# A change to a kernel

A Trainium2 kernel in Tile for eight cores. Each change is traced through the code before it is run; then its result is given, and at the end why.

## The inputs

From the reference program:

~~~python
D_MODEL = 2048
BATCH = 1
SEQ = 512
DEPTH = 1
RNN_WIDTH = D_MODEL // 2
RNN_BLOCKS = 16
RNN_BLOCK_DIM = RNN_WIDTH // RNN_BLOCKS
CONV_WIDTH = 4
LRU_C = 8.0
N_HEADS = 8
HEAD_DIM = 128
ATTN_WIDTH = N_HEADS * HEAD_DIM
IDX_HEADS = 16
IDX_DIM = 64
INDEX_TOPK_MAX = 256
Q_BLOCK = 64
D_FF = 4 * D_MODEL
NORM_EPS = 1e-6
SPLITS = (RNN_WIDTH, RNN_WIDTH, ATTN_WIDTH, ATTN_WIDTH, ATTN_WIDTH,
          IDX_HEADS * IDX_DIM, IDX_DIM, IDX_HEADS, D_MODEL, D_MODEL)
D_IN = sum(SPLITS)
SPLIT_OFFSETS = tuple(int(o) for o in np.cumsum(SPLITS)[:-1])
kernel_name = 'hybrid_rglru_dsa_gated_block'
_drawn_inputs = setup_float32
def setup_float32(seed: int = 0) -> dict:
    key = jax.random.key(0)
    ks = jax.random.split(key, 20)
    f32 = jnp.float32
    def nrm(k, shape, fan_in):
        return jax.random.normal(k, shape, f32) * (fan_in ** -0.5)
    x = jax.random.normal(ks[0], (BATCH, SEQ, D_MODEL), f32)
    norm_mix_g = 1.0 + 0.02 * jax.random.normal(ks[1], (DEPTH, D_MODEL), f32)
    w_in = nrm(ks[2], (DEPTH, D_MODEL, D_IN), D_MODEL)
    conv_w = nrm(ks[3], (DEPTH, CONV_WIDTH, RNN_WIDTH), CONV_WIDTH)
    conv_b = 0.02 * jax.random.normal(ks[4], (DEPTH, RNN_WIDTH), f32)
    w_rg_r = nrm(ks[5], (DEPTH, RNN_BLOCKS, RNN_BLOCK_DIM, RNN_BLOCK_DIM), RNN_BLOCK_DIM)
    b_rg_r = 0.02 * jax.random.normal(ks[6], (DEPTH, RNN_WIDTH), f32)
    w_rg_i = nrm(ks[7], (DEPTH, RNN_BLOCKS, RNN_BLOCK_DIM, RNN_BLOCK_DIM), RNN_BLOCK_DIM)
    b_rg_i = 0.02 * jax.random.normal(ks[8], (DEPTH, RNN_WIDTH), f32)
    u = jax.random.uniform(ks[9], (DEPTH, RNN_WIDTH), f32, 0.9, 0.999)
    a0 = u ** (1.0 / LRU_C)
    lru_lambda = jnp.log(a0) - jnp.log1p(-a0)
    w_branch_rnn = nrm(ks[10], (DEPTH, RNN_WIDTH, D_MODEL), RNN_WIDTH)
    w_branch_attn = nrm(ks[11], (DEPTH, ATTN_WIDTH, D_MODEL), ATTN_WIDTH)
    w_out = nrm(ks[12], (DEPTH, D_MODEL, D_MODEL), D_MODEL)
    norm_mlp_g = 1.0 + 0.02 * jax.random.normal(ks[13], (DEPTH, D_MODEL), f32)
    w_mlp_up = nrm(ks[14], (DEPTH, D_MODEL, D_FF), D_MODEL)
    w_mlp_down = nrm(ks[15], (DEPTH, D_FF, D_MODEL), D_FF)
    norm_final_g = 1.0 + 0.02 * jax.random.normal(ks[16], (D_MODEL,), f32)
    return {'x': x, 'norm_mix_g': norm_mix_g, 'w_in': w_in, 'conv_w': conv_w,
            'conv_b': conv_b, 'w_rg_r': w_rg_r, 'b_rg_r': b_rg_r, 'w_rg_i': w_rg_i,
            'b_rg_i': b_rg_i, 'lru_lambda': lru_lambda, 'w_branch_rnn': w_branch_rnn,
            'w_branch_attn': w_branch_attn, 'w_out': w_out, 'norm_mlp_g': norm_mlp_g,
            'w_mlp_up': w_mlp_up, 'w_mlp_down': w_mlp_down, 'norm_final_g': norm_final_g}
def setup_float32(seed=0):
    import zlib
    import numpy as np
    out = dict(_drawn_inputs(seed))
    spreads = {}
    factors = {'b_rg_r': 48.384, 'b_rg_i': 36.994, 'norm_mlp_g': 3.154, 'norm_final_g': 8.465}
    for name, (base, spread) in spreads.items():
        noise = np.random.default_rng([zlib.crc32(name.encode()), seed]).standard_normal(out[name].shape)
        drawn = base * np.exp(spread * noise) if base else spread * noise
        out[name] = __import__('jax').numpy.asarray(drawn.astype(out[name].dtype))
    for name, factor in factors.items():
        out[name] = (out[name] * factor).astype(out[name].dtype)
    return out
def setup_inputs():
    return {k: jnp.asarray(v).astype(jnp.bfloat16) for k, v in setup_float32(0).items()}
~~~

## The kernel

This version passes the check below.

~~~python
import numpy as np
import ml_dtypes
import concourse.bass as bass
from concourse import mybir
BF = mybir.dt.bfloat16
F32 = mybir.dt.float32
ALU = mybir.AluOpType
ACTF = mybir.ActivationFunctionType
AX = mybir.AxisListType
ALL = ("core_a", "core_b", "hbm")
GROUPS = [list(range(8))]
S = 512
D = 2048
KD = 16
EPS = 1e-6
NEG = -1e30
BIG = 3e38
O_RX, O_RG, O_Q, O_K, O_V, O_IQ, O_IK = 0, 1024, 2048, 3072, 4096, 5120, 6144
O_GA, O_GB = 6224, 6224 + 2048
V_G, V_CW, V_CB, V_BR, V_BI, V_LAM, V_GM = 0, 16, 20, 21, 22, 23, 24
NV = 26
def input_shard_spec():
    return {
        "conv_w": (None, None, ALL),
        "conv_b": (None, ALL),
        "w_rg_r": (None, ALL, None, None),
        "b_rg_r": (None, ALL),
        "w_rg_i": (None, ALL, None, None),
        "b_rg_i": (None, ALL),
        "lru_lambda": (None, ALL),
        "w_branch_rnn": (None, None, ALL),
        "w_branch_attn": (None, None, ALL),
        "w_out": (None, None, ALL),
        "norm_mlp_g": (None, ALL),
        "w_mlp_up": (None, None, ALL),
        "w_mlp_down": (None, None, ALL),
        "norm_final_g": (ALL,),
    }
def _tables():
    bf = ml_dtypes.bfloat16
    p = np.arange(128)
    ident = (p[:, None] == p[None, :]).astype(np.float32)
    stack = (p[:, None] % 64 == np.arange(64)[None, :]).astype(np.float32)
    gsel = (p[:, None] // 8 == p[None, :] // 8).astype(np.float32)
    ones2 = np.zeros((128, 128), np.float32)
    ones2[:2] = 1.0
    const = np.concatenate([ident, NEG * ident, stack, gsel, ones2], axis=1).astype(bf)
    dyn = np.zeros((8, 128, 768), np.float32)
    for r in range(8):
        for half in range(2):
            key = half * 256 + np.arange(256)
            for i in range(64):
                dyn[r, half * 64 + i, :256] = np.where(key <= r * 64 + i, 0.0, NEG)
        slope = 2.0 ** -(r + 1.0)
        k = np.arange(512)
        dyn[r, 0, 256:] = slope * (k // 128) * 128
        dyn[r, 1, 256:] = slope * (k % 128)
    return const, dyn.astype(bf)
def kernel(tc, ins, outs):
    nc = tc.nc
    out = outs[0]
    const_np, dyn_np = _tables()
    const_d = nc.inline_tensor(const_np, name="const_tab")
    dyn_d = nc.inline_tensor(dyn_np, name="dyn_tab")
    w_in = ins["w_in"]
    sync_dep = mybir.DependencyInfo(mybir.DependencyClass.Sync, mybir.DependencyReason.DATA)
    def after(inst, prev):
        if prev is not None:
            tc.add_manual_dep(inst.ins, prev.ins.name, sync_dep, reason="load gating")
    from contextlib import ExitStack
    es = ExitStack()
    with es:
        P = es.enter_context(tc.tile_pool(name="sb", bufs=1))
        PS = es.enter_context(tc.tile_pool(name="ps", bufs=8, space=bass.MemoryType.PSUM))
        E = mybir.EngineType
        es.enter_context(tc.manual_schedule(engines={E.PE, E.Activation, E.DVE, E.Pool}))
        def ps_tile(shape, dt=F32):
            return PS.tile(shape, dt, name="bank", tag="bank")
        def T(name, shape, dt, tag=None, bufs=1):
            return P.tile(shape, dt, name=name, tag=tag or name, bufs=bufs)
        wsrc = w_in[0].rearrange("(k p) c -> p k c", p=128)
        cst = T("cst", [128, 576], BF)
        vec = T("vec", [32, 128], BF)
        w_ikw = T("w_ikw", [128, KD, 80], BF, tag="w8", bufs=2)
        nc.scalar.dma_start(out=cst[:, 0:128], in_=const_d[:, 0:128])
        nc.scalar.dma_start(out=vec[V_G:V_G + 16], in_=ins["norm_mix_g"][0].rearrange("(k p) -> k p", p=128))
        nc.scalar.dma_start(out=w_ikw[:, 0:8, :], in_=wsrc[:, 0:8, O_IK:O_IK + 80])
        pid_s = nc.sync.partition_id()
        xsrc = ins["x"][0].rearrange("(m p) c -> p m c", p=128)
        def load_win(name, off, gate=None):
            t = T(name, [128, KD, 128], BF, tag="w4", bufs=8)
            d = nc.sync.dma_start(out=t[:], in_=wsrc[:, :, bass.ds(pid_s * 128 + off, 128)])
            after(d, gate)
            return t
        def load_gate(name, off, gate=None):
            t = T(name, [128, KD, 256], BF, tag="w8", bufs=2)
            d = nc.sync.dma_start(out=t[:], in_=wsrc[:, :, bass.ds(pid_s * 256 + off, 256)])
            after(d, gate)
            return t
        xown = T("xown", [64, D], BF, tag="s4", bufs=2)
        nc.sync.dma_start(out=xown[:], in_=ins["x"][0, bass.ds(pid_s * 64, 64), :])
        nc.sync.dma_start(out=w_ikw[:, 8:16, :], in_=wsrc[:, 8:16, O_IK:O_IK + 80])
        w_iq = T("w_iq", [128, KD, 128], BF, tag="w4", bufs=8)
        iqsrc = wsrc[:, :, bass.ds(pid_s * 128 + O_IQ, 128)]
        nc.sync.dma_start(out=w_iq[:, 0:8, :], in_=iqsrc[:, 0:8, :])
        ident = cst[:, 0:128]
        negI = cst[:, 128:256]
        stackI = cst[:, 256:320]
        gsel_b = cst[:, 320:448]
        ones2 = cst[0:2, 448:576]
        eps_t = T("eps_t", [128, 1], F32)
        nc.gpsimd.memset(eps_t[:], EPS)
        bd = T("bd", [128, 2, 128], BF)
        nc.gpsimd.memset(bd[:], 0.0)
        ones_f = T("ones_f", [64, 128], F32)
        nc.gpsimd.memset(ones_f[:], 1.0)
        xraw = T("xraw", [128, 4, 8, 4, 64], BF, tag="big_x")
        iqG = T("iqG", [128, 8, 128], BF)
        ikG = T("ikG", [128, 2, S], BF)
        rbc = T("rbc", [128, S], F32)
        maskG = T("maskG", [128, 4, S], BF)
        cm1 = tc.collective(replica_groups=GROUPS, sems=9, shared_outs=[t[:] for t in [xraw, iqG, ikG, rbc, maskG]])
        cc = cm1.__enter__()
        nsem = [0]
        def send(dst, src, **kw):
            s = cc.sems[nsem[0]]
            nsem[0] += 1
            inc = cc.remote_dma_broadcast_einops(dst, src, remote_sem=s, **kw)
            return s, inc
        def recv(si, dst):
            cc.wait_inc(si[0], si[1], acquire=[dst])
        pre = T("w_up", [128, KD * 1024], BF, tag="w_up")
        wq_h = pre[:, 0:2048].rearrange("p (k f) -> p k f", k=KD)
        wq_l = pre[:, 2048:4096].rearrange("p (k f) -> p k f", k=KD)
        wk_h = pre[:, 4096:5376].rearrange("p (k f) -> p k f", k=KD)
        wk_l = pre[:, 5376:6656].rearrange("p (k f) -> p k f", k=KD)
        xoT = pre[:, 6656:7680].rearrange("p (k f) -> p k f", k=KD)
        pv = ps_tile([128, 32], BF)
        nc.tensor.transpose(pv[:, 0:16], vec[0:16, :], ident[0:16, 0:16])
        gcol = T("gcol", [128, 16], F32)
        nc.vector.tensor_copy(gcol[:], pv[:, 0:16])
        def split(w, hi, lo, n, engs):
            for j in range(0, KD, 4):
                gb = gcol[:, j:j + 4].unsqueeze(2).to_broadcast([128, 4, n])
                tmp = T("tmp", [128, 4, n], F32, tag="f32w", bufs=6)
                engs[j // 4].tensor_tensor(tmp[:], w[:, j:j + 4, :], gb, ALU.mult)
                nc.scalar.copy(hi[:, j:j + 4, :], tmp[:])
                yield lambda j=j, tmp=tmp: nc.vector.tensor_tensor(lo[:, j:j + 4, :], tmp[:], hi[:, j:j + 4, :], ALU.subtract)
        ik_gen = split(w_ikw, wk_h, wk_l, 80, [nc.vector] * 4)
        ik_lo = [next(ik_gen), next(ik_gen)]
        for b in range(4):
            pt = ps_tile([128, 4, 64], BF)
            for kk in range(4):
                k = b * 4 + kk
                i = nc.tensor.transpose(pt[:, kk, :], xown[:, k * 128:(k + 1) * 128], ident[0:64, 0:64])
            nc.vector.tensor_copy(xoT[:, b * 4:b * 4 + 4, :], pt[:])
            if b == 0:
                after(nc.sync.dma_start(out=w_iq[:, 8:16, :], in_=iqsrc[:, 8:16, :]), i)
            s = send(xraw[:, b].rearrange("p r k f -> p r (k f)"), xoT[:, b * 4:b * 4 + 4, :].rearrange("p k f -> p (k f)"),
                     repeat="R p f -> S p R f")
            recv(s, xraw[:, b].rearrange("p r k f -> p r (k f)"))
        ident_f = T("ident_f", [64, 64], F32)
        g_x = nc.gpsimd.tensor_copy(ident_f[:], ident[0:64, 0:64])
        w_rx = load_win("w_rx", O_RX, g_x)
        def xr(k):
            return xraw[:, k // 4, :, k % 4, :]
        ik_lo += list(ik_gen)
        iq_gen = split(w_iq, wq_h, wq_l, 128, [nc.vector, nc.gpsimd, nc.vector, nc.gpsimd])
        sso = T("sso", [64, 5], F32)
        def sumsq(b):
            jx = T("jx", [64, 1024], BF)
            nc.scalar.activation(jx[:], xown[:, b * 1024:(b + 1) * 1024], ACTF.Square, accum_out=sso[:, 3 + b:4 + b])
        ik_lo[0]()
        ik_lo[1]()
        iq_lo = [next(iq_gen)]
        ik_lo[2]()
        ik_lo[3]()
        iq_lo.append(next(iq_gen))
        iq_lo[0]()
        sumsq(0)
        iq_lo[1]()
        sumsq(1)
        ps_o = ps_tile([64, 80])
        for i in range(2 * KD):
            w, k = (wk_h if i < KD else wk_l), i % KD
            nc.tensor.matmul(ps_o[:], lhsT=xoT[:, k, :], rhs=w[:, k, :], start=(i == 0), stop=(i == 2 * KD - 1))
        xT = T("xT", [128, KD, S], BF, tag="big_xT")
        def scale_x(k):
            nc.vector.tensor_scalar(xT[:, k, :].rearrange("p (r f) -> p r f", r=8), xr(k), gcol[:, k:k + 1], None, ALU.mult)
        ps_iq = ps_tile([128, S])
        def iq_mm(ks):
            for w in (wq_h, wq_l):
                for k in ks:
                    i = nc.tensor.matmul(ps_iq[:], lhsT=w[:, k, :], rhs=xr(k), start=(w is wq_h and k == 0), stop=(w is wq_l and k == KD - 1))
            return i
        iq_mm(range(0, 4))
        iq_mm(range(4, 8))
        scale_x(0)
        nc.vector.tensor_tensor(sso[:, 0:1], sso[:, 3:4], sso[:, 4:5], ALU.add)
        nc.scalar.activation(sso[:, 1:2], sso[:, 0:1], ACTF.Sqrt, bias=eps_t[0:64, :], scale=1.0 / D)
        scale_x(1)
        iq_lo.append(next(iq_gen))
        nc.vector.reciprocal(sso[:, 2:3], sso[:, 1:2])
        ikr = T("ikr", [64, 2, 64], F32)
        nc.vector.tensor_scalar(ikr[:], ps_o[:, 0:64].unsqueeze(1).to_broadcast([64, 2, 64]), sso[:, 2:3], None, ALU.mult)
        iq_lo.append(next(iq_gen))
        dg = T("dg", [64, 64], F32)
        nc.gpsimd.tensor_scalar(dg[:], ident[0:64, 0:64], sso[:, 2:3], None, ALU.mult)
        iq_lo[2]()
        iq_lo[3]()
        ps_ik = ps_tile([128, 64])
        i_ik = nc.tensor.transpose(ps_ik[:], ikr.rearrange("p a f -> p (a f)"), ident_f[:])
        g_s = i_ik
        pb = ps_tile([128, 64])
        after(nc.sync.dma_start(out=cst[:, 128:576], in_=const_d[:, 128:576]), g_s)
        after(nc.sync.dma_start(out=vec[V_CW:V_CW + 4], in_=ins["conv_w"][0]), g_s)
        after(nc.sync.dma_start(out=vec[V_CB:V_CB + 1], in_=ins["conv_b"][:, :]), g_s)
        after(nc.sync.dma_start(out=vec[V_BR:V_BR + 1], in_=ins["b_rg_r"][:, :]), g_s)
        after(nc.sync.dma_start(out=vec[V_BI:V_BI + 1], in_=ins["b_rg_i"][:, :]), g_s)
        after(nc.sync.dma_start(out=vec[V_LAM:V_LAM + 1], in_=ins["lru_lambda"][:, :]), g_s)
        after(nc.sync.dma_start(out=vec[V_GM:V_GM + 2], in_=ins["norm_mlp_g"][0].rearrange("(k p) -> k p", p=128)), g_s)
        nc.tensor.matmul(pb[:], lhsT=ones_f[:], rhs=dg[:], start=True, stop=True)
        iq_mm(range(8, 12))
        ikT = T("ikT", [128, 2, 64], BF)
        nc.scalar.copy(ikT[:, 0, :], ps_ik[:])
        nc.vector.tensor_tensor(ikT[:, 1, :], ps_ik[:], ikT[:, 0, :], ALU.subtract)
        s_ik = send(ikG[:], ikT[:], repeat="R p t f -> S p t (R f)")
        recv(s_ik, ikG[:])
        rbo = T("rbo", [128, 64], F32)
        nc.scalar.copy(rbo[:], pb[:])
        rbv = rbc.rearrange("p (r f) -> p r f", r=8)
        s_rb = send(rbv, rbo[:], repeat="R p f -> S p R f")
        recv(s_rb, rbv)
        iwc = T("iwc", [128, 3, 8], F32)
        iw_v = ps_o[:, 64:80].rearrange("p (a b) -> p a b", b=2)
        nc.vector.tensor_copy(iwc[0:64, 0, :], iw_v[:, :, 0])
        nc.vector.tensor_copy(iwc[64:128, 0, :], iw_v[:, :, 1])
        nc.gpsimd.tensor_scalar(iwc[:, 1, :], iwc[:, 0, :], 0.0, 2.0, ALU.is_ge, ALU.mult)
        nc.gpsimd.tensor_scalar(iwc[:, 1, :], iwc[:, 1, :], -1.0, None, ALU.add)
        nc.gpsimd.tensor_tensor(iwc[:, 2, :], iwc[:, 0, :], iwc[:, 1, :], ALU.mult)
        for k in range(2, 8):
            scale_x(k)
        iq_mm(range(12, 16))
        for k in range(8, 10):
            scale_x(k)
        for k in range(10, 12):
            nc.scalar.activation(xT[:, k, :].rearrange("p (r f) -> p r f", r=8), xr(k), ACTF.Copy, scale=gcol[:, k:k + 1])
        iq_v = ps_iq.rearrange("p (s f) -> p s f", s=8)
        iqT = [T(f"iqT{h}", [128, 8, 64], BF) for h in range(2)]
        own, oth = [slice(0, 64), slice(64, 128)], [slice(64, 128), slice(0, 64)]
        for h in range(2):
            nc.scalar.copy(iqT[h][own[h]], iq_v[own[h]])
            i_q = nc.vector.tensor_tensor(iqT[h][oth[h]], iq_v[own[h]], iqT[h][own[h]], ALU.subtract)
            s_iq = send(iqG[:, :, h * 64:(h + 1) * 64], iqT[h].rearrange("p s f -> p (s f)"), rearrange="R p (S f) -> S p R f", sizes={"S": 8})
            recv(s_iq, iqG[:, :, h * 64:(h + 1) * 64])
            if h == 1:
                w_rg = load_win("w_rg", O_RG, i_q)
        for k in range(12, 16):
            scale_x(k)
        dynt = T("dynt", [128, 768], BF)
        nc.sync.dma_start(out=dynt[:], in_=dyn_d[bass.ds(pid_s, 1), :, :].rearrange("o p f -> p (o f)"))
        for i, wn in enumerate(["w_rg_r", "w_rg_i"]):
            for b in range(2):
                nc.sync.dma_start(out=bd[b * 64:(b + 1) * 64, i, b * 64:(b + 1) * 64], in_=ins[wn][0, b])
        iwd = T("iwd", [128, 8, 64], BF)
        for p in range(8):
            nc.gpsimd.tensor_scalar(iwd[:, p, :], stackI, iwc[:, 1, p:p + 1], None, ALU.mult)
        def proj(w, c0=0, ks=range(KD), ps=None):
            ps = ps or ps_tile([128, S])
            first = None
            for k in ks:
                i = nc.tensor.matmul(ps[:], lhsT=w[:, k, c0:c0 + 128], rhs=xT[:, k, :], start=(k == 0), stop=(k == KD - 1))
                first = first or i
            return ps, first
        pv2 = ps_tile([128, 32], BF)
        nc.tensor.transpose(pv2[:, 0:NV], vec[0:NV, :], ident[0:NV, 0:NV])
        vT = T("vT", [128, NV], F32)
        nc.scalar.copy(vT[:], pv2[:, 0:NV])
        cb = vT[:, V_CB:V_CB + 1]
        hb = T("hbias", [128, 2], F32)
        nc.gpsimd.tensor_scalar(hb[:], vT[:, V_BR:V_BI + 1], 0.5, None, ALU.mult)
        sp = T("sp", [128, 8], F32)
        lam = vT[:, V_LAM:V_LAM + 1]
        nc.gpsimd.tensor_scalar(sp[:, 0:1], lam, 0.0, -1.0, ALU.min, ALU.mult)
        nc.scalar.activation(sp[:, 1:2], lam, ACTF.Abs)
        nc.scalar.activation(sp[:, 2:3], sp[:, 1:2], ACTF.Exp, scale=-1.0)
        nc.scalar.activation(sp[:, 3:4], sp[:, 2:3], ACTF.Ln, bias=1.0)
        nc.gpsimd.tensor_tensor(sp[:, 4:5], sp[:, 0:1], sp[:, 3:4], ALU.add)
        c2 = T("c2", [128, 2], F32)
        nc.gpsimd.tensor_scalar(c2[:, 0:1], sp[:, 4:5], -4.0, None, ALU.mult)
        nc.gpsimd.tensor_scalar(c2[:, 1:2], sp[:, 4:5], -2.0, None, ALU.mult)
        ps_rx, g_rx = proj(w_rx)
        rx = T("rx", [128, 3 + S], F32)
        nc.gpsimd.memset(rx[:, 0:3], 0.0)
        nc.vector.tensor_tensor(rx[:, 3:3 + S], ps_rx[:], rbc[:], ALU.mult)
        ps_s = ps_tile([128, 256])
        rls = []
        def heads(p):
            for h in range(2):
                nc.tensor.matmul(ps_s[h * 64:(h + 1) * 64, :], lhsT=iwd[:, p, :], rhs=rls[p][:, h * 256:(h + 1) * 256],
                                 start=(p == 0), stop=(p == 7), skip_group_check=True)
        for p in range(8):
            ps_l = ps_tile([128, S])
            i = nc.tensor.matmul(ps_l[:], lhsT=iqG[:, p, :], rhs=ikG[:, 0, :], start=True, stop=False)
            if p == 0:
                w_q = load_win("w_q", O_Q, i)
                w_k = load_win("w_k", O_K, i)
            nc.tensor.matmul(ps_l[:], lhsT=iqG[:, p, :], rhs=ikG[:, 1, :], start=False, stop=True)
            rl = T("rl", [128, S], BF, tag="rl", bufs=3)
            if p % 2 == 0:
                nc.scalar.activation(rl[:], ps_l[:], ACTF.Relu, scale=iwc[:, 2, p:p + 1])
            else:
                nc.vector.tensor_scalar(rl[:], ps_l[:], iwc[:, 2, p:p + 1], 0.0, ALU.mult, ALU.max)
            rls.append(rl)
            if p >= 2:
                heads(p - 2)
        ps_rg, g_rg = proj(w_rg, ks=range(3))
        heads(6)
        proj(w_rg, ks=range(3, 5), ps=ps_rg)
        heads(7)
        score = T("score", [128, 256], F32)
        nc.vector.tensor_tensor(score[:], ps_s[:], dynt[:, 0:256], ALU.add)
        vals = T("vals", [128, 129], F32)
        nc.gpsimd.memset(vals[:, 0:1], BIG)
        work = T("work", [128, 256], F32)
        cur = score
        for r in range(16):
            v8 = vals[:, 1 + r * 8:9 + r * 8]
            nc.vector.max(out=v8, in_=cur[:])
            if r < 15:
                nc.vector.match_replace(out=work[:], in_to_replace=v8, in_values=cur[:], imm_value=-BIG)
                cur = work
        vb = T("vb", [64, 129], F32)
        nc.vector.tensor_copy(vb[:], vals[64:128, ::-1])
        mn = T("mn", [64, 129], F32)
        nc.vector.tensor_tensor(mn[:], vals[0:64, :], vb[:], ALU.min)
        thrs = T("thrs", [128, 1], F32)
        nc.vector.tensor_reduce(out=thrs[0:64, :], in_=mn[:], axis=AX.X, op=ALU.max)
        nc.vector.tensor_scalar(thrs[0:64, :], thrs[0:64, :], -1e29, None, ALU.max)
        nc.vector.tensor_copy(thrs[64:128, :], thrs[0:64, :])
        um = T("um", [128, 256], BF)
        nc.vector.tensor_scalar(um[:], score[:], thrs[:], None, ALU.is_lt)
        proj(w_rg, ks=range(5, KD), ps=ps_rg)
        w_v = load_win("w_v", O_V, g_rg)
        w_ga = load_gate("w_ga", O_GA, g_rg)
        xc = T("xc", [128, S], F32, tag="f32w", bufs=6)
        nc.scalar.activation(xc[:], rx[:, 0:S], ACTF.Identity, bias=cb, scale=vT[:, V_CW:V_CW + 1])
        for j in range(1, 4):
            cj = T("cj", [128, S], F32, tag="f32w", bufs=6)
            nc.scalar.activation(cj[:], rx[:, j:j + S], ACTF.Copy, scale=vT[:, V_CW + j:V_CW + j + 1])
            nc.gpsimd.tensor_tensor(xc[:], xc[:], cj[:], ALU.add)
        xcb = T("xcb", [128, S], BF)
        nc.gpsimd.tensor_copy(xcb[:], xc[:])
        rgu = T("rgu", [128, S], F32, tag="f32w", bufs=6)
        nc.scalar.copy(rgu[:], ps_rg[:])
        nc.gpsimd.tensor_tensor(rgu[:], rgu[:], rbc[:], ALU.mult)
        ps_q, g_q = proj(w_q)
        w_up = T("w_up", [128, 2, KD, 512], BF)
        upsrc = ins["w_mlp_up"][0].rearrange("(k p) c -> p k c", p=128)
        wosrc = ins["w_out"][0].rearrange("(k p) c -> p k c", p=128)
        dnsrc = ins["w_mlp_down"][0].rearrange("(r f p) c -> p r f c", f=8, p=128)
        w_dn, w_oh, n_up = [], [], [0]
        def load_up(n, g):
            for i in range(n_up[0], n_up[0] + n):
                h, k = i // 4, i % 4 * 4
                after(nc.sync.dma_start(out=w_up[:, h, k:k + 4, :], in_=upsrc[:, k:k + 4, h * 512:h * 512 + 512]), g)
            n_up[0] += n
        def load_dn(g):
            r = len(w_dn)
            t = T("w_dn", [128, 8, 256], BF, tag="w4", bufs=8)
            after(nc.sync.dma_start(out=t[:], in_=dnsrc[:, r]), g)
            w_dn.append(t)
        def load_wo(g):
            kh = len(w_oh)
            t = T("w_o", [128, 8, 256], BF, tag="w4", bufs=8)
            after(nc.sync.dma_start(out=t[:], in_=wosrc[:, kh * 8:kh * 8 + 8, :]), g)
            w_oh.append(t)
        def load_br(name, src, g):
            t = T(name, [128, 8, 256], BF, tag="w4", bufs=8)
            after(nc.sync.dma_start(out=t[:], in_=ins[src][0].rearrange("(k p) c -> p k c", p=128)), g)
            return t
        w_gb = load_gate("w_gb", O_GB, g_q)
        w_brr = load_br("w_brr", "w_branch_rnn", g_q)
        qu = T("qu", [128, S], F32, tag="f32w", bufs=6)
        nc.scalar.activation(qu[:], ps_q[:], ACTF.Copy, scale=128.0 ** -0.5)
        qT = T("qT", [128, S], BF)
        nc.gpsimd.tensor_tensor(qT[:], qu[:], rbc[:], ALU.mult)
        ps_r = ps_tile([128, S])
        nc.tensor.matmul(ps_r[:], lhsT=bd[:, 0, :], rhs=xcb[:], start=True, stop=True)
        ps_i = ps_tile([128, S])
        nc.tensor.matmul(ps_i[:], lhsT=bd[:, 1, :], rhs=xcb[:], start=True, stop=True)
        thr = T("thr", [128, S], F32, tag="f32w", bufs=6)
        nc.scalar.activation(thr[:], ps_r[:], ACTF.Tanh, bias=hb[:, 0:1], scale=0.5)
        thi = T("thi", [128, S], F32, tag="f32w", bufs=6)
        nc.scalar.activation(thi[:], ps_i[:], ACTF.Tanh, bias=hb[:, 1:2], scale=0.5)
        Tz = T("Tz", [128, S], F32, tag="f32w", bufs=6)
        nc.scalar.activation(Tz[:], thr[:], ACTF.Tanh, bias=c2[:, 1:2], scale=c2[:, 1:2])
        at = thr
        nc.scalar.activation(at[:], thr[:], ACTF.Exp, bias=c2[:, 0:1], scale=c2[:, 0:1])
        u1 = thi
        nc.scalar.activation(u1[:], thi[:], ACTF.Identity, bias=1.0)
        nc.gpsimd.tensor_tensor(u1[:], u1[:], xc[:], ALU.mult)
        ap1 = T("ap1", [128, S], F32, tag="f32w", bufs=6)
        nc.scalar.activation(ap1[:], at[:], ACTF.Identity, bias=1.0)
        nc.gpsimd.tensor_tensor(u1[:], u1[:], ap1[:], ALU.mult)
        sq, gl = Tz, rgu
        nc.scalar.activation(sq[:], Tz[:], ACTF.Relu, scale=-0.25)
        nc.scalar.activation(gl[:], rgu[:], ACTF.Gelu_apprx_tanh)
        ps_k, g_k = proj(w_k)
        w_bra = load_br("w_bra", "w_branch_attn", g_k)
        load_wo(g_k)
        load_wo(g_k)
        ku = T("ku", [128, S], F32, tag="f32w", bufs=6)
        nc.scalar.copy(ku[:], ps_k[:])
        kT = T("kT", [128, S], BF)
        nc.gpsimd.tensor_tensor(kT[:], ku[:], rbc[:], ALU.mult)
        nc.scalar.activation(sq[:], sq[:], ACTF.Sqrt)
        nc.gpsimd.tensor_tensor(u1[:], u1[:], sq[:], ALU.mult)
        ps_v = ps_tile([128, 4, 128])
        g_v = None
        for m in range(4):
            for k in range(KD):
                i = nc.tensor.matmul(ps_v[:, m, :], lhsT=xT[:, k, m * 128:(m + 1) * 128], rhs=w_v[:, k, :],
                                     start=(k == 0), stop=(k == KD - 1))
                g_v = g_v or i
        xres = T("xres", [128, 4, 256], BF, tag="s2")
        after(nc.sync.dma_start(out=xres[:], in_=xsrc[:, :, bass.ds(pid_s * 256, 256)]), g_v)
        load_up(2, g_v)
        vt = T("vt", [128, 4, 128], BF)
        nc.scalar.copy(vt[:], ps_v[:])
        tg = [T(f"tg{i}", [128, S], BF) for i in range(4)]
        def gate(w, gi, t, cs, later=False, ps_g=None, k0=0, k1=KD):
            n = cs.stop - cs.start
            ps_g = ps_g or ps_tile([128, n])
            first = None
            for k in range(k0, k1):
                i = nc.tensor.matmul(ps_g[:], lhsT=w[:, k, t * 128:(t + 1) * 128], rhs=xT[:, k, cs], start=(k == 0), stop=(k == KD - 1))
                first = first or i
            if k1 < KD:
                return ps_g
            def evac():
                gf = T("gf", [128, n], F32, tag="f32w", bufs=6)
                nc.vector.tensor_tensor(gf[:], ps_g[:], rbc[:, cs], ALU.mult)
                nc.scalar.activation(tg[2 * gi + t][:, cs], gf[:], ACTF.Tanh, scale=0.5)
            if later:
                return first, evac
            evac()
            return first
        ALLC, H0, H1 = slice(0, 512), slice(0, 256), slice(256, 512)
        HS = [H0, H1]
        gate(w_ga, 0, 0, ALLC)
        ps_m = ps_tile([128, 2, 128], BF)
        for j in range(2):
            nc.tensor.transpose(ps_m[:, j, :], um[:, j * 128:(j + 1) * 128], ident)
        mT = T("mT", [128, 4, 64], BF)
        nc.vector.tensor_copy(mT.rearrange("p (h j) q -> p j h q", h=2), ps_m.rearrange("p j (h q) -> p j h q", h=2))
        s_m = send(maskG[:], mT[:], repeat="R p k q -> S p k (R q)")
        recv(s_m, maskG[:])
        cm1.__exit__(None, None, None)
        yG = T("yG", [128, 2, 8 * S], BF, tag="y16")
        yaG = yG[:, 0].rearrange("p (r f) -> p r f", r=8)
        ybG = [yG[:, 1, h * 2048:(h + 1) * 2048].rearrange("p (r f) -> p r f", r=8) for h in range(2)]
        mGt = T("mGt", [128, 2, 2, 8, 256], BF, tag="big_x")
        mG = [mGt[:, h] for h in range(2)]
        cm1 = tc.collective(replica_groups=GROUPS, sems=7, shared_outs=[yG[:], mGt[:]])
        cc = cm1.__enter__()
        nsem[0] = 0
        hs = T("hs", [128, S], F32, tag="f32w", bufs=6)
        nc.vector.tensor_tensor_scan(hs[:], at[:], u1[:], 0.0, ALU.mult, ALU.add)
        yaT = T("yaT", [128, S], BF)
        nc.gpsimd.tensor_tensor(yaT[:], hs[:], gl[:], ALU.mult)
        s_ya = send(yaG, yaT[:], repeat="R p f -> S p R f")
        recv(s_ya, yaG)
        KORD = list(range(0, KD, 2)) + list(range(1, KD, 2))
        g = gate(w_ga, 0, 1, ALLC)
        load_up(2, g)
        al = dynt[0:2, 256:768]
        ps_a, pn, pT, ps_y = {}, {}, {}, {}
        def att_a(qc):
            nk = (qc + 1) * 128
            a = ps_a[qc] = ps_tile([128, S])
            nc.tensor.matmul(a[:, :nk], lhsT=qT[:, qc * 128:(qc + 1) * 128], rhs=kT[:, :nk], start=True, stop=False)
            for kc in range(qc + 1):
                nc.tensor.matmul(a[:, kc * 128:(kc + 1) * 128], lhsT=maskG[:, kc, qc * 128:(qc + 1) * 128], rhs=negI,
                                 start=False, stop=False, skip_group_check=True)
            nc.tensor.matmul(a[:, :nk], lhsT=ones2, rhs=al[:, :nk], start=False, stop=True)
            nm = T("nm", [128, 1], F32, tag="nm", bufs=4)
            nc.vector.tensor_reduce(out=nm[:], in_=a[:, :nk], axis=AX.X, op=ALU.max, negate=True)
            pe = T("pe", [128, S], BF, tag="pe", bufs=2)
            sm = T("sm", [128, 1], F32, tag="sm", bufs=4)
            nc.scalar.activation(pe[:, :nk], a[:, :nk], ACTF.Exp, bias=nm[:], accum_out=sm[:])
            rs = T("rs", [128, 1], F32, tag="rs", bufs=4)
            nc.vector.reciprocal(rs[:], sm[:])
            nc.vector.scalar_tensor_tensor(pe[:, :nk], pe[:, :nk], rs[:], rbc[:, :nk], ALU.mult, ALU.mult)
            pn[qc] = pe
        def att_b(qc):
            ps_t = ps_tile([128, 4, 128], BF)
            for kc in range(qc + 1):
                nc.tensor.transpose(ps_t[:, kc, :], pn[qc][:, kc * 128:(kc + 1) * 128], ident)
            t = pT[qc] = T("pT", [128, 4, 128], BF, tag="pT", bufs=2)
            nc.scalar.copy(t[:, :qc + 1, :], ps_t[:, :qc + 1, :])
        def att_c(qc):
            h = qc // 2
            if qc % 2 == 0:
                ps_y[h] = ps_tile([128, 256])
            for kc in range(qc + 1):
                nc.tensor.matmul(ps_y[h][:, (qc % 2) * 128:(qc % 2 + 1) * 128], lhsT=vt[:, kc, :], rhs=pT[qc][:, kc, :],
                                 start=(kc == 0), stop=(kc == qc))
        def att_send(h):
            ybT = T(f"ybT{h}", [128, 256], BF)
            nc.vector.tensor_copy(ybT[:], ps_y[h][:])
            s = send(ybG[h], ybT[:], repeat="R p f -> S p R f")
            recv(s, ybG[h])
        mA = {}
        def br_rnn(t, h):
            ps_b = ps_tile([128, 256])
            for k in range(8):
                i = nc.tensor.matmul(ps_b[:], lhsT=w_brr[:, k, t * 128:(t + 1) * 128], rhs=yaG[:, k, HS[h]], start=(k == 0), stop=(k == 7))
            m1 = mA[t, h] = T("m1", [128, 256], F32, tag="f32w", bufs=6)
            nc.vector.scalar_tensor_tensor(m1[:], tg[t][:, HS[h]], 1.0, ps_b[:], ALU.add, ALU.mult)
            return i
        def br_attn(h):
            for t in range(2):
                mT2 = T(f"mx{h}{t}", [128, 256], BF)
                ps_b = ps_tile([128, 256])
                for k in range(8):
                    nc.tensor.matmul(ps_b[:], lhsT=w_bra[:, k, t * 128:(t + 1) * 128], rhs=ybG[h][:, k, :], start=(k == 0), stop=(k == 7))
                m2 = T("m2", [128, 256], F32, tag="ru", bufs=2)
                nc.vector.scalar_tensor_tensor(m2[:], tg[2 + t][:, HS[h]], 1.0, ps_b[:], ALU.add, ALU.mult)
                nc.vector.tensor_tensor(mT2[:], m2[:], mA[t, h][:], ALU.add)
                s = send(mG[h][:, t], mT2[:], repeat="R p f -> S p R f")
                recv(s, mG[h][:, t])
        att_a(0)
        att_a(1)
        g, evac = gate(w_gb, 1, 0, H0, later=True)
        load_up(2, g)
        att_b(0)
        att_b(1)
        evac()
        att_a(2)
        att_c(0)
        att_c(1)
        att_send(0)
        g, evac = gate(w_gb, 1, 1, H0, later=True)
        load_up(2, g)
        att_a(3)
        evac()
        att_b(2)
        gate(w_gb, 1, 0, H1)
        att_b(3)
        br_rnn(0, 0)
        att_c(2)
        br_rnn(1, 0)
        att_c(3)
        att_send(1)
        br_attn(0)
        gate(w_gb, 1, 1, H1)
        br_rnn(0, 1)
        br_rnn(1, 1)
        br_attn(1)
        cm1.__exit__(None, None, None)
        hGt = T("hGt", [128, 2, 2, 8, 256], BF, tag="big_xT")
        hG = [hGt[:, h] for h in range(2)]
        ssG = [T(f"ssG{h}", [128, 8, 2], F32) for h in range(2)]
        hrow = T("hrow", [128, 4, 256], F32, tag="s4", bufs=2)
        cm2 = tc.collective(replica_groups=GROUPS, sems=7, shared_outs=[hGt[:], ssG[0][:], ssG[1][:]])
        cc = cm2.__enter__()
        nsem[0] = 0
        ssl = T("ssl", [128, 4], F32)
        hT = [[T(f"hT{h}{t}", [128, 256], BF) for t in range(2)] for h in range(2)]
        hbf = [T(f"hbf{m}", [128, 256], BF) for m in range(4)]
        ps_h = {}
        def wout(m, i0, i1):
            h, mm = m // 2, m % 2
            if i0 == 0:
                ps_h[m] = ps_tile([128, 256])
            for i in range(i0, i1):
                k = KORD[i]
                i_w = nc.tensor.matmul(ps_h[m][:], lhsT=mG[h][:, k % 2, k // 2, mm * 128:(mm + 1) * 128], rhs=w_oh[k // 8][:, k % 8, :],
                                 start=(i == 0), stop=(i == KD - 1))
            if i1 == KD:
                nc.vector.scalar_tensor_tensor(hbf[m][:], ps_h[m][:], 0.5, xres[:, m, :], ALU.mult, ALU.add)
                nc.vector.scalar_tensor_tensor(hrow[:, m, :], ps_h[m][:], 0.5, xres[:, m, :], ALU.mult, ALU.add)
                jk = T("jk", [128, 256], BF, tag="jk")
                nc.scalar.activation(jk[:], hrow[:, m, :], ACTF.Square, accum_out=ssl[:, m:m + 1])
            return i_w
        def h_t(m):
            h, mm = m // 2, m % 2
            ps_t = ps_tile([128, 2, 128], BF)
            for t in range(2):
                nc.tensor.transpose(ps_t[:, t, :], hbf[m][:, t * 128:(t + 1) * 128], ident)
            nc.vector.tensor_scalar(hT[h][0][:, mm * 128:(mm + 1) * 128], ps_t[:, 0, :], vT[:, V_GM:V_GM + 1], None, ALU.mult)
            nc.scalar.activation(hT[h][1][:, mm * 128:(mm + 1) * 128], ps_t[:, 1, :], ACTF.Copy, scale=vT[:, V_GM + 1:V_GM + 2])
        def h_send(h):
            for t in range(2):
                s = send(hG[h][:, t], hT[h][t][:], repeat="R p f -> S p R f")
                recv(s, hG[h][:, t])
        wout(0, 0, KD)
        wout(1, 0, 8)
        h_t(0)
        wout(1, 8, KD)
        wout(2, 0, 5)
        h_t(1)
        h_send(0)
        wout(2, 5, KD)
        wout(3, 0, 8)
        h_t(2)
        i_w3 = wout(3, 8, KD)
        gfin = T("gfin", [128, 256], BF)
        after(nc.sync.dma_start(out=gfin[:], in_=ins["norm_final_g"].rearrange("(o f) -> o f", o=1).to_broadcast([128, 256])), i_w3)
        actT = T("actT", [128, 4, 8, 128], BF, tag="w8", bufs=2)
        def up(h, f):
            ps_u = ps_tile([128, 256])
            for n, k in enumerate(KORD):
                i = nc.tensor.matmul(ps_u[:], lhsT=w_up[:, f // 4, k, f % 4 * 128:(f % 4 + 1) * 128], rhs=hG[h][:, k % 2, k // 2, :],
                                     start=(n == 0), stop=(n == KD - 1))
            ru = T("ru", [128, 256], F32, tag="ru", bufs=2)
            nc.scalar.activation(ru[:], ps_u[:], ACTF.Relu)
            ru2 = ru.rearrange("p (m q) -> p m q", m=2)
            nc.vector.tensor_tensor(actT[:, 2 * h:2 * h + 2, f, :], ru2, ru2, ALU.mult)
            return i
        def act_send(dst, m, f0, f1):
            s = send(dst[:, :, f0:f1, :].rearrange("p r f q -> p r (f q)"), actT[:, m, f0:f1, :].rearrange("p f q -> p (f q)"),
                     repeat="R p f -> S p R f")
            recv(s, dst[:, :, f0:f1, :].rearrange("p r f q -> p r (f q)"))
        def down(m):
            cols = fin_c(m)
            pd = {c.start: ps_tile([128, c.stop - c.start]) for c in cols}
            order = [(r, f, c) for r in range(7) for f in range(8) for c in cols] + [(7, f, c) for c in cols for f in range(8)]
            for r, f, c in order:
                nc.tensor.matmul(pd[c.start][:], lhsT=actG[m][:, r, f, :], rhs=w_dn[r][:, f, c],
                                 start=(r == 0 and f == 0), stop=(r == 7 and f == 7))
            return pd
        def fin_c(m):
            return [slice(0, 128), slice(128, 256)] if m == 3 else [slice(0, 256)]
        def fin_q(m):
            return [slice(0, 64), slice(64, 128)] if m == 3 else [slice(0, 128)]
        def evac(m, pd):
            h2 = T("h2", [128, 256], F32, tag="hf", bufs=2)
            jk = T("jk", [128, 256], BF, tag="jk")
            hg = T("hg", [128, 256], BF, tag="ob", bufs=2)
            n = len(fin_c(m))
            sf = T("sf", [128, 2], F32, tag="sf", bufs=2)
            for i, cs in enumerate(fin_c(m)):
                nc.vector.scalar_tensor_tensor(h2[:, cs], pd[cs.start][:], r2[:, m:m + 1], hrow[:, m, cs], ALU.mult, ALU.add)
                nc.scalar.activation(jk[:, cs], h2[:, cs], ACTF.Square, accum_out=sf[:, i:i + 1])
                nc.vector.tensor_tensor(hg[:, cs], h2[:, cs], gfin[:, cs], ALU.mult)
            s = send(ssF[:, m, :, 0:n], sf[:, 0:n], repeat="R p f -> S p R f")
            recv(s, ssF[:, m, :, 0:n])
            for q in fin_q(m):
                s = send(finG[q, m], hg[q], repeat="R p f -> S p R f")
                recv(s, finG[q, m])
        def store(m):
            sm = T("fsum", [128, 1], F32, tag="fsum", bufs=2)
            nc.vector.tensor_reduce(out=sm[:], in_=ssF[:, m, :, 0:len(fin_c(m))], axis=AX.XY, op=ALU.add)
            sd = T("sd", [128, 1], F32, tag="sd", bufs=2)
            nc.scalar.activation(sd[:], sm[:], ACTF.Sqrt, bias=eps_t[:], scale=1.0 / D)
            rf = T("rf", [128, 1], F32, tag="rf", bufs=2)
            nc.vector.reciprocal(rf[:], sd[:])
            for q in fin_q(m):
                nc.vector.tensor_scalar(finG[q, m, 0:6, :], finG[q, m, 0:6, :], rf[q], None, ALU.mult)
                nc.scalar.activation(finG[q, m, 6:8, :], finG[q, m, 6:8, :], ACTF.Copy, scale=rf[q])
                nc.sync.dma_start(out=out[0, m * 128 + q.start:m * 128 + q.stop, :], in_=finG[q, m].rearrange("p r f -> p (r f)"))
        i = up(0, 0)
        h_t(3)
        h_send(1)
        s = send(ssG[0][:], ssl[:, 0:2], repeat="R p f -> S p R f")
        recv(s, ssG[0][:])
        s = send(ssG[1][:], ssl[:, 2:4], repeat="R p f -> S p R f")
        recv(s, ssG[1][:])
        cm2.__exit__(None, None, None)
        actG = [T(f"actG{m}", [128, 8, 8, 128], BF, tag=tag) for m, tag in enumerate(["y16", "big_x"])]
        cm3 = tc.collective(replica_groups=GROUPS, sems=4, shared_outs=[t[:] for t in actG])
        cc = cm3.__enter__()
        nsem[0] = 0
        ssm = T("ssm", [128, 4], F32)
        r2 = T("r2", [128, 4], F32)
        for h in range(2):
            nc.vector.tensor_reduce(out=ssm[:, 2 * h:2 * h + 2], in_=ssG[h].rearrange("p r m -> p m r"), axis=AX.X, op=ALU.add)
        nc.vector.tensor_scalar(ssm[:], ssm[:], 1.0 / D, EPS, ALU.mult, ALU.add)
        nc.vector.reciprocal(r2[:], ssm[:])
        load_dn(i)
        for f in range(1, 8):
            i = up(0, f)
            load_dn(i)
            if f % 4 == 3:
                for m in range(2):
                    act_send(actG[m], m, f - 3, f + 1)
        for f in range(8):
            up(1, f)
        cm3.__exit__(None, None, None)
        actG2 = T("actG2", [128, 2, 8, 8, 128], BF, tag="w_up")
        actG += [actG2[:, 0], actG2[:, 1]]
        finG = T("finG", [128, 4, 8, 256], BF, tag="big_xT")
        ssF = T("ssF", [128, 4, 8, 2], F32)
        cm3 = tc.collective(replica_groups=GROUPS, sems=11, shared_outs=[actG2[:], finG[:], ssF[:]])
        cc = cm3.__enter__()
        nsem[0] = 0
        act_send(actG[2], 2, 0, 8)
        act_send(actG[3], 3, 0, 8)
        for m in range(4):
            pd = down(m)
            if m:
                store(m - 1)
            evac(m, pd)
        store(3)
        cm3.__exit__(None, None, None)
~~~

## The check

Each version is built for the chip and then run in the instruction-level simulator with its race detector on. The run must end, and the outputs must be finite and agree with the reference within bounds. A version can fail by a data race, a semaphore race, a deadlock, NaN or inf, wrong values, a read of memory that it has not written, or a refusal by the build. The simulator fills memory that was never written with NaN and refuses most reads of bytes that still belong to an earlier tile. Tile gives a tile its slot at its first write; tiles of one tag take their slots in the order in which the code first writes them, while other ready work may be reordered; a deadlock over slots is found when the kernel is built.

## Change 1, to the kernel above

~~~diff
--- before.py
+++ after.py
@@ -165,17 +165,14 @@
         def xr(k):
             return xraw[:, k // 4, :, k % 4, :]
         ik_lo += list(ik_gen)
-        iq_gen = split(w_iq, wq_h, wq_l, 128, [nc.vector, nc.gpsimd, nc.vector, nc.gpsimd])
+        iq_gen = split(w_iq, wq_h, wq_l, 128, [nc.gpsimd, nc.vector, nc.vector, nc.gpsimd])
         sso = T("sso", [64, 5], F32)
         def sumsq(b):
             jx = T("jx", [64, 1024], BF)
             nc.scalar.activation(jx[:], xown[:, b * 1024:(b + 1) * 1024], ACTF.Square, accum_out=sso[:, 3 + b:4 + b])
-        ik_lo[0]()
-        ik_lo[1]()
-        iq_lo = [next(iq_gen)]
-        ik_lo[2]()
-        ik_lo[3]()
-        iq_lo.append(next(iq_gen))
+        for lo_op in ik_lo:
+            lo_op()
+        iq_lo = [next(iq_gen), next(iq_gen)]
         iq_lo[0]()
         sumsq(0)
         iq_lo[1]()
@@ -196,22 +193,22 @@
         iq_mm(range(0, 4))
         iq_mm(range(4, 8))
         scale_x(0)
+        iq_lo.append(next(iq_gen))
         nc.vector.tensor_tensor(sso[:, 0:1], sso[:, 3:4], sso[:, 4:5], ALU.add)
         nc.scalar.activation(sso[:, 1:2], sso[:, 0:1], ACTF.Sqrt, bias=eps_t[0:64, :], scale=1.0 / D)
+        iq_lo[2]()
+        iq_mm(range(8, 12))
+        iq_lo.append(next(iq_gen))
         scale_x(1)
-        iq_lo.append(next(iq_gen))
         nc.vector.reciprocal(sso[:, 2:3], sso[:, 1:2])
         ikr = T("ikr", [64, 2, 64], F32)
         nc.vector.tensor_scalar(ikr[:], ps_o[:, 0:64].unsqueeze(1).to_broadcast([64, 2, 64]), sso[:, 2:3], None, ALU.mult)
-        iq_lo.append(next(iq_gen))
         dg = T("dg", [64, 64], F32)
         nc.gpsimd.tensor_scalar(dg[:], ident[0:64, 0:64], sso[:, 2:3], None, ALU.mult)
-        iq_lo[2]()
         iq_lo[3]()
         ps_ik = ps_tile([128, 64])
         i_ik = nc.tensor.transpose(ps_ik[:], ikr.rearrange("p a f -> p (a f)"), ident_f[:])
         g_s = i_ik
-        pb = ps_tile([128, 64])
         after(nc.sync.dma_start(out=cst[:, 128:576], in_=const_d[:, 128:576]), g_s)
         after(nc.sync.dma_start(out=vec[V_CW:V_CW + 4], in_=ins["conv_w"][0]), g_s)
         after(nc.sync.dma_start(out=vec[V_CB:V_CB + 1], in_=ins["conv_b"][:, :]), g_s)
@@ -219,8 +216,8 @@
         after(nc.sync.dma_start(out=vec[V_BI:V_BI + 1], in_=ins["b_rg_i"][:, :]), g_s)
         after(nc.sync.dma_start(out=vec[V_LAM:V_LAM + 1], in_=ins["lru_lambda"][:, :]), g_s)
         after(nc.sync.dma_start(out=vec[V_GM:V_GM + 2], in_=ins["norm_mlp_g"][0].rearrange("(k p) -> k p", p=128)), g_s)
+        pb = ps_tile([128, 64])
         nc.tensor.matmul(pb[:], lhsT=ones_f[:], rhs=dg[:], start=True, stop=True)
-        iq_mm(range(8, 12))
         ikT = T("ikT", [128, 2, 64], BF)
         nc.scalar.copy(ikT[:, 0, :], ps_ik[:])
         nc.vector.tensor_tensor(ikT[:, 1, :], ps_ik[:], ikT[:, 0, :], ALU.subtract)
@@ -272,6 +269,7 @@
                 i = nc.tensor.matmul(ps[:], lhsT=w[:, k, c0:c0 + 128], rhs=xT[:, k, :], start=(k == 0), stop=(k == KD - 1))
                 first = first or i
             return ps, first
+        ps_rx, g_rx = proj(w_rx)
         pv2 = ps_tile([128, 32], BF)
         nc.tensor.transpose(pv2[:, 0:NV], vec[0:NV, :], ident[0:NV, 0:NV])
         vT = T("vT", [128, NV], F32)
@@ -289,7 +287,6 @@
         c2 = T("c2", [128, 2], F32)
         nc.gpsimd.tensor_scalar(c2[:, 0:1], sp[:, 4:5], -4.0, None, ALU.mult)
         nc.gpsimd.tensor_scalar(c2[:, 1:2], sp[:, 4:5], -2.0, None, ALU.mult)
-        ps_rx, g_rx = proj(w_rx)
         rx = T("rx", [128, 3 + S], F32)
         nc.gpsimd.memset(rx[:, 0:3], 0.0)
         nc.vector.tensor_tensor(rx[:, 3:3 + S], ps_rx[:], rbc[:], ALU.mult)
@@ -448,7 +445,7 @@
             return first
         ALLC, H0, H1 = slice(0, 512), slice(0, 256), slice(256, 512)
         HS = [H0, H1]
-        gate(w_ga, 0, 0, ALLC)
+        ps_ga = gate(w_ga, 0, 0, ALLC, k1=4)
         ps_m = ps_tile([128, 2, 128], BF)
         for j in range(2):
             nc.tensor.transpose(ps_m[:, j, :], um[:, j * 128:(j + 1) * 128], ident)
@@ -456,6 +453,7 @@
         nc.vector.tensor_copy(mT.rearrange("p (h j) q -> p j h q", h=2), ps_m.rearrange("p j (h q) -> p j h q", h=2))
         s_m = send(maskG[:], mT[:], repeat="R p k q -> S p k (R q)")
         recv(s_m, maskG[:])
+        gate(w_ga, 0, 0, ALLC, ps_g=ps_ga, k0=4)
         cm1.__exit__(None, None, None)
         yG = T("yG", [128, 2, 8 * S], BF, tag="y16")
         yaG = yG[:, 0].rearrange("p (r f) -> p r f", r=8)
@@ -472,8 +470,6 @@
         s_ya = send(yaG, yaT[:], repeat="R p f -> S p R f")
         recv(s_ya, yaG)
         KORD = list(range(0, KD, 2)) + list(range(1, KD, 2))
-        g = gate(w_ga, 0, 1, ALLC)
-        load_up(2, g)
         al = dynt[0:2, 256:768]
         ps_a, pn, pT, ps_y = {}, {}, {}, {}
         def att_a(qc):
@@ -530,7 +526,10 @@
                 nc.vector.tensor_tensor(mT2[:], m2[:], mA[t, h][:], ALU.add)
                 s = send(mG[h][:, t], mT2[:], repeat="R p f -> S p R f")
                 recv(s, mG[h][:, t])
+        ps_ga = gate(w_ga, 0, 1, ALLC, k1=10)
         att_a(0)
+        g = gate(w_ga, 0, 1, ALLC, ps_g=ps_ga, k0=10)
+        load_up(2, g)
         att_a(1)
         g, evac = gate(w_gb, 1, 0, H0, later=True)
         load_up(2, g)
@@ -547,8 +546,8 @@
         evac()
         att_b(2)
         gate(w_gb, 1, 0, H1)
+        br_rnn(0, 0)
         att_b(3)
-        br_rnn(0, 0)
         att_c(2)
         br_rnn(1, 0)
         att_c(3)
~~~

### Trace

1. Hunks in order.
 (a) The `split(w_iq, ...)` engine list becomes gpsimd, vector, vector, gpsimd. All four `ik_lo` closures run before the first two `next(iq_gen)`. Touches tag `f32w` (6 slots), `wk_l`, `wq_h`, `wq_l`.
 (b) The third `next`, `iq_lo[2]`, `iq_mm(range(8, 12))` and the fourth `next` move up, ahead of `ps_ik`. Touches the `ps_iq` bank and `sso`.
 (c) The `pb` tile call moves down, and the old `iq_mm(8..12)` call goes.
 (d) `proj(w_rx)` moves ahead of the `pv2` transpose.
 (e) `gate(w_ga, 0, 0)` is cut at k=4 around the mask transposes, send and recv.
 (f) `gate(w_ga, 0, 1)` moves past the function definitions and is cut at k=10 around `att_a(0)`; its `load_up(2, g)` follows.
 (g) `br_rnn(0, 0)` goes before `att_b(3)`.

2. Hunk (a): does the six-slot `f32w` tag block an in-order engine? The first writes are ik j=0, 4, 8, 12 (four slots), then iq j=0 on Pool and j=4 on DVE (slots five and six). The seventh, iq j=8, needs one released. The first ik `tmp` is read by its ACT copy and by `ik_lo[0]`, both written earlier in program order. The eighth, iq j=12 on Pool, needs a second ik slot, whose readers are again behind it. `manual_schedule` lists PE, Activation, DVE and Pool, so their streams follow the code, and every release precedes its taker. No cycle forms.

3. Is the new engine placement legal? Iteration j=0 on Pool is `tensor_tensor(tmp, w_iq[:, 0:4, :], gb, mult)`, all in SBUF: `w_iq` is an SBUF tile and `gcol` was copied out of `pv` by DVE. Iteration j=8 on DVE has the same operands. The skill's ban on GpSimd touching PSUM is not met. The `lo` closures stay on `nc.vector`, reading `tmp` and `hi`; `hi` is written by the ACT copy issued inside the same `next`. A cross-engine semaphore is needed from Pool to ACT and DVE, and Tile derives it from tile accesses.

4. Does the ik matmul still get finished weights? `ps_o` reads `wk_h` and `wk_l` for k=0..15. The `for lo_op in ik_lo` loop runs four closures: two from the first `next` calls and two from `ik_lo += list(ik_gen)`. All precede the `ps_o` loop, so j=0, 4, 8 and 12 are covered. The change in position neither drops nor repeats a closure.

5. Hunk (b), counting generator steps: two initial `next` calls, one after `scale_x(0)`, one after `iq_mm(8..12)`; total four, equal to `range(0, 16, 4)`. `iq_lo[2]` and `iq_lo[3]` are each called once, after their append.

6. Does `iq_mm(range(8, 12))` read unwritten `wq` bytes? It needs `wq_h[:, 8:12]` and `wq_l[:, 8:12]`. The third `next` writes the first through ACT, and `iq_lo[2]()` writes the second through DVE; both are traced immediately above the call. `xr(8..11)` is `xraw[:, 2]`, received in the b=2 trip of the transpose loop. The source `w_iq[:, 8:12, :]` comes from the DMA gated on the b=0 transpose, which is far earlier on PE. Trip `iq_mm(12..16)` comes later, after `iq_lo[3]()`.

7. Do the accumulation flags still hold? The calls run 0..4, 4..8, 8..12, 12..16. `start` is true only for `wq_h` at k=0 and `stop` only for `wq_l` at k=15, so the sum sequence is the old one. Between them PE issues the `ps_ik` transpose and the `pb` matmul, both with their own bank tile. The skill says a first matmul clears the bits of its own bank only, so the open `ps_iq` group keeps its bits.

8. Could the sso chain knot? DVE order: `scale_x(0)`, tmp j=8, sso add, `iq_lo[2]`, `scale_x(1)`, reciprocal, `ikr`, `iq_lo[3]`. ACT order: two Squares, hi j=8, Sqrt, hi j=12. Pool order: tmp j=12, `dg`. The sso add waits on the Squares; the Sqrt waits on the add; the reciprocal waits on the Sqrt; `dg` waits on the reciprocal. PE waits on `iq_lo[2]` and then on `ikr`. Each arrow points to earlier text, so there is no loop.

9. Hunk (c): `pb` is a name whose slot is taken at its first write, the matmul, which follows the `ps_ik` transpose in both versions. Allocation order does not alter. The `after(..., g_s)` DMAs use `g_s = i_ik`, set above them. `cst[:, 128:576]` is first read later, by `stackI` and friends.

10. Hunk (d): are all 16 slices of `xT` written before `proj(w_rx)`? `scale_x` covers 0, 1, 2..7, 8..9 and 12..15; the ACT loop covers 10 and 11. All are above. `w_rx` was loaded with gate `g_x`. `ps_rx` now takes its bank before `pv2`; `g_rx` has no later reader. The bank stays held until the `rx` multiply on DVE, which waits only for `rbc` and the preceding work. The first-write order is pv, four pt, `ps_o`, `ps_iq`, `ps_ik`, `pb`, `ps_rx`, `pv2`; the tiles whose banks are reused have copies traced earlier.

11. Hunk (e): the first part runs k=0..3, with `start` at 0 and no `stop`; since k1=4 < 16 it returns `ps_g` before `evac` is defined. The second part passes `ps_g=ps_ga, k0=4`, so k=4..15 with `stop` at 15, then evacuates. Would `ps_g or ps_tile` fetch a new tile? `proj` uses the same `ps or ps_tile(...)` form with `ps_rg` split across `heads`, and a new tile there would lose partial sums; so an existing tile is truthy. `ps_m` has its own bank.

12. Does the mask exchange suffer? `um` is finished on DVE before the PE transposes; `mT` is copied and sent; the ninth send of cm1 (4 x, ik, rb, 2 iq, mask) uses index 8 of `sems=9`, as before. The recv now precedes the remaining gate matmuls, but a peer's send needs only its own earlier work, so a wait there ends on every core. `__exit__` still follows the last recv.

13. `f32w` order from here: gf for (0,0), `hs`, gf for (0,1), gb tiles, then `m1` tiles. The split gates do not change it. The gf of (0,0) is released by its ACT Tanh, traced at once; `hs` by Pool's `yaT`.

14. Hunk (f): ten matmuls of (0,1), then `att_a(0)` in another bank, then k=10..15. `att_a(0)` needs `qT`, `kT`, `maskG`, `al`, all set earlier; `al` is still defined before. The call returns `first`, the k=10 matmul, so `load_up(2, g)` gets an instruction. `load_up` calls total 2+2+2+2 = 8 pieces, covering h=0..1, k=0..12 in fours.

15. Bank rotation: ga(0,1), a0, a1, gb, t0, t1, a2, y0, then gb(1,1) as the ninth. By then ga(0,1) has been evacuated in program order. The longest holder, y0, is copied in `att_send(0)`, long before eight more first writes.

16. Hunk (g): `br_rnn(0, 0)` needs `yaG`, `w_brr` and `tg[0]`; all precede. `tg[1]` is written before `br_rnn(1, 0)`. `att_b(3)` transposes `pn[3]` and writes `pT[3]` into a 2-slot tag; `pT[1]` was last read by `att_c(1)`, earlier. The `m1` order, (0,0) then (1,0), is unchanged.

17. Weighing: every moved reader still follows its writers, counts of semaphores, closures and loads are unchanged, and no slot wait points forward. The riskiest new access is `iq_mm(range(8, 12))` reading `wq_l[:, 8:12]`, closed by `iq_lo[2]()` directly above it. The builder's internals for `wait_inc` are not shown, leaving small doubt. The forecast is a pass.

Verdict before the run: it passes the check (chance of passing: 92 in 100).

### Result

The version passed the check.

## Why change 1 passed

A near version read memory that it had not written, or went out of bounds:

~~~text
concourse.bass_interp.WorkerFailure: Worker process crashed during simulation: 1 (exit code 1), 3 (exit code 1), 4 (exit code 1), 6 (exit code 1), 7 (exit code 1), 8 (exit code 1)
Worker 1 raised RuntimeError: Attempt to read data for sbuf tensor w_up_129 (id: 19) accessed memory that's uninitialized
(The other workers' errors are in this exception's `raised`, and on stderr.)
~~~

From that version to this one:

~~~diff
--- before.py
+++ after.py
@@ -193,5 +193,4 @@
         iq_mm(range(0, 4))
         iq_mm(range(4, 8))
-        iq_mm(range(8, 12))
         scale_x(0)
         iq_lo.append(next(iq_gen))
@@ -199,4 +198,5 @@
         nc.scalar.activation(sso[:, 1:2], sso[:, 0:1], ACTF.Sqrt, bias=eps_t[0:64, :], scale=1.0 / D)
         iq_lo[2]()
+        iq_mm(range(8, 12))
         iq_lo.append(next(iq_gen))
         scale_x(1)
@@ -210,4 +210,11 @@
         i_ik = nc.tensor.transpose(ps_ik[:], ikr.rearrange("p a f -> p (a f)"), ident_f[:])
         g_s = i_ik
+        after(nc.sync.dma_start(out=cst[:, 128:576], in_=const_d[:, 128:576]), g_s)
+        after(nc.sync.dma_start(out=vec[V_CW:V_CW + 4], in_=ins["conv_w"][0]), g_s)
+        after(nc.sync.dma_start(out=vec[V_CB:V_CB + 1], in_=ins["conv_b"][:, :]), g_s)
+        after(nc.sync.dma_start(out=vec[V_BR:V_BR + 1], in_=ins["b_rg_r"][:, :]), g_s)
+        after(nc.sync.dma_start(out=vec[V_BI:V_BI + 1], in_=ins["b_rg_i"][:, :]), g_s)
+        after(nc.sync.dma_start(out=vec[V_LAM:V_LAM + 1], in_=ins["lru_lambda"][:, :]), g_s)
+        after(nc.sync.dma_start(out=vec[V_GM:V_GM + 2], in_=ins["norm_mlp_g"][0].rearrange("(k p) -> k p", p=128)), g_s)
         pb = ps_tile([128, 64])
         nc.tensor.matmul(pb[:], lhsT=ones_f[:], rhs=dg[:], start=True, stop=True)
~~~

The easiest break is the moved `iq_mm(range(8, 12))`. For each of `wq_h` and `wq_l` it reads slices 8..11, which are views of `pre`, a tile named `w_up`. `wq_h[:, 8:12]` is written by the `nc.scalar.copy` inside the third `next(iq_gen)`; `wq_l[:, 8:12]` is written by the closure `iq_lo[2]()`. In this version both stand above the call, so the dependencies Tile derives from tile accesses make the matmuls wait.

The near version had the call directly after `iq_mm(range(4, 8))`, ahead of that `next`. The loop takes `wq_h` first, so its first matmul at k=8 read bytes no earlier instruction had written, and a later write gives no read-after-write edge. The message says just that: `w_up_129` "accessed memory that's uninitialized". It names no instruction and there are two tiles called `w_up`, but only `pre` has an access that differs between the two versions. The later weight tile's loads and reads are the same in both. The seven loads that the printed diff also adds write `cst` and `vec`, so their absence is not what this message reports.

The deciding rule is the check's: a matmul's read of unwritten memory is refused. That Tile tracks dependencies through accesses in traced order explains why no wait rescues the read. In the original kernel `iq_mm(range(8, 12))` stood below `iq_lo[2]()`. The simulator pass says nothing about a chip.

The trace in hindsight. The forecast was right. Step 6 decided it: it names both writers of slices 8..11 and places them above the call, and the near run failed where that order is missing. Three steps are false in part. Step 13 lists "gb tiles, then m1 tiles"; three gb `gf` tiles come first, then `m1` for (0,0) and (1,0), then the `gf` of `gate(w_gb, 1, 1, H1)`, then two more `m1`. Its finding that the split leaves the order unchanged stands. Step 12 speaks of a wait at the moved recv, but `cc.wait_inc` there only declares the count that `maskG` will gain and holds no engine: the remaining gate matmuls do not wait, and the first access to `maskG` that does is the read in `att_a(0)`. Step 15 calls y0 the longest holder, but no bank is taken between y0's first write and its copy, while the bank of `gate(w_gb, 1, 0, H0)` is held across t0 and t1; the rotation still closes, because that bank too is evacuated before its slot comes round. Step 11 inferred tile truthiness from `proj`, an inference about an unprinted class. Step 17's doubt about `wait_inc` did not bear on the result; the pass shows no fault from it.

To carry over. When a matmul group over part of a lazily produced operand is moved up, check that both the generator step that writes the high half and the closure that writes the low half for exactly those slices are traced above it.
